# A change to a kernel

A Trainium2 kernel in Tile. Each change is traced through the code before it is run; then its result is given, and at the end why.

## The inputs

From the reference program:

~~~python
D_MODEL = 1024
BATCH = 1
SEQ = 512
DEPTH = 2
CTX_LEN = 256
GRID_W = 64
Q_BLOCK = 128
ROPE_BASE = 10000.0
HEAD_DIM = 64
N_BRANCH = 4
BRANCH_W = D_MODEL // N_BRANCH
MLA_HEADS = 4
MLA_Q_LORA = D_MODEL // 4
MLA_KV_LORA = D_MODEL // 8
MLA_NOPE = 64
MLA_ROPE = 32
MLA_V = 64
MLA_SCALE = (MLA_NOPE + MLA_ROPE) ** -0.5
RWKV_HEADS = 4
RWKV_N = 64
RWKV_DECAY_LORA = 64
RWKV_AAA_LORA = 64
RWKV_GN_EPS = 64e-5
RWKV_DECAY_SCALE = math.exp(-0.5)
RWKV_SPLITS = (BRANCH_W, BRANCH_W, BRANCH_W,
               RWKV_DECAY_LORA, RWKV_DECAY_LORA, RWKV_AAA_LORA, RWKV_AAA_LORA)
RWKV_SHIFT_W = sum(RWKV_SPLITS)
GQA_Q_HEADS = 4
GQA_KV_HEADS = 2
GQA_SCALE = HEAD_DIM ** -0.5
DIFF_HEADS = 4
DIFF_D = 32
DIFF_V = 64
DIFF_SCALE = DIFF_D ** -0.5
ALPHA = (2 * DEPTH) ** 0.25
BETA = (8 * DEPTH) ** -0.25
IN_W = sum(IN_SPLITS)
kernel_name = "hybrid_mla_rwkv7_gqa_diffattn_dit"
~~~

The reference program's inputs, by name, type and shape:

~~~text
x: float32 [1, 512, 1024]
c: float32 [1, 1024]
ctx: float32 [1, 256, 1024]
c_ctx: float32 [1024]
ada_w: float32 [2, 1024, 3072]
ada_b: float32 [2, 3072]
in_w: float32 [2, 1024, 7840]
mla_q_norm: float32 [2, 256]
mla_w_uq: float32 [2, 256, 384]
mla_kv_norm: float32 [2, 128]
mla_w_ukv: float32 [2, 128, 512]
rwkv_mu: float32 [2, 2, 1024]
rwkv_w0: float32 [2, 2, 256]
rwkv_w_up: float32 [2, 2, 64, 256]
rwkv_a0: float32 [2, 2, 256]
rwkv_a_up: float32 [2, 2, 64, 256]
rwkv_k_k: float32 [2, 256]
rwkv_k_a: float32 [2, 256]
rwkv_r_k: float32 [2, 256]
rwkv_gn_w: float32 [2, 256]
rwkv_gn_b: float32 [2, 256]
gqa_q_norm: float32 [2, 64]
gqa_k_norm: float32 [2, 64]
diff_lambda: float32 [2, 4, 32]
diff_subln: float32 [2, 64]
merge_b: float32 [2, 4096]
branch_w: float32 [2, 4, 256, 1024]
out_w: float32 [2, 1024, 1024]
ln_g: float32 [2, 1024]
ln_b: float32 [2, 1024]
~~~

## The kernel

This version passes the check below. Parts that the changes do not touch are left out, as marked.

~~~python
import math
from contextlib import ExitStack
import numpy as np
import concourse.bass as bass
import concourse.tile as tile
from concourse import mybir
from concourse._compat import with_exitstack
F32 = mybir.dt.float32
F32R = mybir.dt.float32r
I32 = mybir.dt.int32
BF16 = mybir.dt.bfloat16
AF = mybir.ActivationFunctionType
ALU = mybir.AluOpType
AX = mybir.AxisListType
DEPTH = 2
D = 1024
CTX = 256
LAT = 512
T = CTX + LAT
NT = T // 128
NCT = CTX // 128
GRID_W = 64
MLA_SCALE = 96 ** -0.5
GQA_SCALE = 64 ** -0.5
DIFF_SCALE = 32 ** -0.5
HALF_DECAY = 0.5 * math.exp(-0.5)
ALPHA = (2 * DEPTH) ** 0.25
GN_EPS = 64e-5
WCOLS = 1280
WBUFS = 5
NSLOT = (2, 2)
LEAD = (6, 1)
RATE = (1.0, 1.0)
FILL = ((0.8, 0.6, 1.0), (0.5, 0.4, 0.5))
QN = 256
GC = 2
def _cols():
# ... lines 38 to 46 left out
    b["wd"], b["ad"] = r(672 + 768, 128), r(672 + 896, 128)
    for i, o in enumerate((416, 1696, 2464, 3488)):
        b[f"og{i}"] = r(o, 256)
    for i in range(4):
# ... lines 51 to 53 left out
def _offsets():
    off, o = {}, 0
    for n, c in _cols().items():
        off[n] = (o, len(c))
        o += 8 * len(c) + (256 if n[:2] == "mg" else 0)
    return off, o
_PP = {}
# ... lines 61 to 65 left out
NPP = _o
_BC = {}
# ... lines 68 to 71 left out
NBC = _o
_BC_ATTN, _BC_RWKV = ("gqn", "gkn", "sub", "lam"), ("gnw", "gnb")
def _consts():
    c = {}
    row = np.repeat(np.arange(LAT // GRID_W), GRID_W).astype(np.float32)
    col = np.tile(np.arange(GRID_W), LAT // GRID_W).astype(np.float32)
# ... lines 78 to 101 left out
    c["sm0"] = np.tile(sm.reshape(1, 65 * GC), (128, 1))
# ... lines 103 to 109 left out
_ROPE = ("C64", "S64", "C32", "S32")
_ALWAYS = ("ident", "ones")
_MASKS = ("sm0", "sm1", "eye2", "gm0", "gm1") + tuple(f"lm{d}_{l}" for d in range(2) for l in range(6))
def _const_layout():
    lay, o = {}, 0
    c = _consts()
    groups = {"rope": _ROPE, "always": _ALWAYS, "masks": _MASKS,
              "rwkv": tuple(n for n in c if n not in _ROPE + _ALWAYS + _MASKS)}
    for g, names in groups.items():
        start = o
        for n in names:
            lay[n] = (g, o - start, c[n].shape[1])
            o += c[n].shape[1]
        groups[g] = (start, o - start, names)
    return lay, groups
def _prep(inp):
# ... lines 126 to 162 left out
    return {k: np.ascontiguousarray(v) for k, v in f.items()}
def run(gen):
    while True:
        try:
            next(gen)
        except StopIteration as e:
            return e.value
def beside(first, second, rate):
    due = 0.0
    for _ in first:
        due += rate
        while due >= 1:
            due -= 1
            next(second, None)
class _Kernel:
    def __init__(self, ctx, tc, a, out, tap):
# ... lines 179 to 181 left out
        pool = lambda name, bufs=1, **k: ctx.enter_context(tc.tile_pool(name=name, bufs=bufs, **k))
# ... lines 183 to 191 left out
    def t(self, pool, shape, tag, dt=F32, bufs=None):
        self.n += 1
        k = {} if bufs is None else {"bufs": bufs}
        return pool.tile(shape, dt, tag=tag, name=f"{tag}_{self.n}", **k)
    def tap(self, name, ap):
        if self.tap_fn is not None:
            self.tap_fn(self, name, ap)
    def psum(self, **tags):
        st = ExitStack()
        self.ps = {}
        for k, (banks, bufs) in tags.items():
            self.ps[k] = (banks, st.enter_context(
                self.tc.tile_pool(name=f"ps{k}{self.n}", bufs=bufs, space=bass.MemoryType.PSUM)))
        return st
    def with_bank(self, gen, tag):
        while True:
            keep, self.ps["A"] = self.ps["A"], self.ps[tag]
            try:
                next(gen)
            except StopIteration:
                return
            finally:
                self.ps["A"] = keep
            yield
    def P(self, tag):
        banks, pool = self.ps[tag]
        return self.t(pool, [128, banks, 512] if banks > 1 else [128, 512], "ps")
    def rsqrt(self, y, a, shape):
        v = self.nc.vector
        v.tensor_scalar(out=y.bitcast(I32), in0=a.bitcast(I32), scalar1=1, scalar2=None, op0=ALU.logical_shift_right)
        v.tensor_scalar(out=y.bitcast(I32), in0=y.bitcast(I32), scalar1=-1.0, scalar2=float(0x5F3759DF),
                        op0=ALU.mult, op1=ALU.add)
        u = self.t(self.sp, shape, "rsq", bufs=4)
        for _ in range(3):
            v.tensor_tensor(out=u, in0=y, in1=y, op=ALU.mult)
            v.scalar_tensor_tensor(out=u, in0=u, scalar=-0.5, in1=a, op0=ALU.mult, op1=ALU.mult)
            v.scalar_tensor_tensor(out=y, in0=u, scalar=1.5, in1=y, op0=ALU.add, op1=ALU.mult)
# ... lines 229 to 246 left out
    def mm3(self, outs, lh, ll, rh, rl, first, last):
        for p, (w, x) in enumerate(((lh, rh), (lh, rl), (ll, rh))):
            for o, s in outs:
                self.nc.tensor.matmul(o, lhsT=w, rhs=x[:, s] if s is not None else x,
                                      start=first and p == 0, stop=last and p == 2)
    def layer_norm_stats(self, st, eps):
        v = self.nc.vector
        mv = self.t(self.sp, [128, 2], "lnmv", bufs=4)
        v.bn_aggr(out=mv, in_=st)
        ve = self.t(self.sp, [128, 1], "lnve")
        v.tensor_scalar(out=ve, in0=mv[:, 1:2], scalar1=eps, scalar2=None, op0=ALU.add)
        rs = self.t(self.sp, [128, 1], "lnrs", bufs=4)
        self.rsqrt(rs, ve, [128, 1])
        return mv[:, 0:1], rs
# ... lines 261 to 274 left out
    def load_group(self, group, pool):
        lay, groups = _const_layout()
        o, n, names = groups[group]
        ct = self.t(pool, [128, n], "cst" + group, bufs=1)
        (self.nc.sync if group == "always" else self.nc.scalar).dma_start(out=ct, in_=self.a["cst"][:, o:o + n])
        for k in names:
            self.c[k] = ct[:, lay[k][1]:lay[k][1] + lay[k][2]]
    def load_masks(self, pool):
        lay, groups = _const_layout()
        o, n, names = groups["masks"]
        ct = self.t(pool, [128, n], "cstmasks", BF16, bufs=1)
        for i in range(0, n, 1024):
            raw = self.t(self.wp, [128, WCOLS], "wx", bufs=WBUFS)
            m = min(1024, n - i)
            self.nc.scalar.dma_start(out=raw[:, :m], in_=self.a["cst"][:, o + i:o + i + m])
            self.nc.scalar.activation(out=ct[:, i:i + m], in_=raw[:, :m], func=AF.Copy)
        for k in names:
            self.c[k] = ct[:, lay[k][1]:lay[k][1] + lay[k][2]]
    def layer_vectors(self, l):
        nc = self.nc
        pp = self.t(self.cp, [128, NPP], "pp", bufs=2)
        nc.sync.dma_start(out=pp, in_=self.a["pp"][l])
        return {k: pp[:, o:o + w] for k, (o, w) in _PP.items()}
    def load_rows(self, l, names, pool):
        a, b = _BC[names[0]][0], sum(_BC[names[-1]])
        bc = self.t(pool, [128, b - a], "bc", bufs=1)
        self.nc.scalar.dma_start(out=bc, in_=self.a["bc"][l][a:b].partition_broadcast(128))
        self.bc = {k: bc[:, _BC[k][0] - a:sum(_BC[k]) - a] for k in names}
    def new_ada(self):
        return self.t(self.cp, [128, 24, 2], "ada", bufs=2)
    def ada(self, l, ad, pp, pool, blocks, ahead=None):
        nc = self.nc
        for b in blocks:
            ps = self.P("A")
            for q in range(4):
                c = (b * 4 + q) * 1024
                if ahead is None:
                    yield from self.take_w()
                    w = self.t(self.wp, [128, WCOLS], "wx", bufs=WBUFS)
                else:
                    w = self.t(ahead[0], [128, 1024], "adaw", bufs=ahead[1])
                nc.sync.dma_start(out=w[:, :1024], in_=self.a["adaw"][l][:, c:c + 1024])
                for k in range(2):
                    nc.tensor.matmul(ps[:2], lhsT=self.cc[:, 2 * q + k], rhs=w[:, k * 512:k * 512 + 512],
                                     start=q == 0 and k == 0, stop=q == 3 and k == 1)
                self.wbusy = False
                yield
            row = self.t(pool, [128, 772], "rawsh", bufs=1)
            nc.scalar.activation(out=row[:2, :512], in_=ps[:2], func=AF.Copy)
            ps = self.P("A")
            for j in range(4):
                nc.tensor.transpose(ps[:, 2 * j:2 * j + 2], row[:2, j * 128:(j + 1) * 128], self.ident[:2, :2])
            yield
            for j in range(4):
                jj = 4 * b + j
                nc.vector.tensor_scalar(out=ad[:, jj], in0=ps[:, 2 * j:2 * j + 2], scalar1=pp["ada_b"][:, jj:jj + 1],
                                        scalar2=1.0 if jj < 16 and jj % 2 == 0 else 0.0, op0=ALU.add, op1=ALU.add)
    def gate_rows(self, ad, seg):
        nc = self.nc
        g = self.t(self.hp, [128, 1024], f"gate{seg}", bufs=1)
        for h in range(2):
            ps = self.P("A")
            for k in range(4):
                nc.tensor.matmul(ps[:, k * 128:k * 128 + 128], lhsT=ad[:, 16 + 4 * h + k, seg:seg + 1].to_broadcast([128, 128]),
                                 rhs=self.ident, start=True, stop=True)
            nc.scalar.activation(out=g[:, 512 * h:512 * h + 512], in_=ps, func=AF.Copy)
        return g
# ... lines 342 to 355 left out
    def normalise_all(self, xs, pool):
        nc, v = self.nc, self.nc.vector
        mv = self.t(pool, [128, NT, 2], "mv", bufs=1)
        for t, x in enumerate(xs):
            st = self.t(self.sp, [128, 2, 6], "lnst")
            for i in range(2):
# ... lines 362 to 366 left out
        v.scalar_tensor_tensor(out=nb, in0=mv[:, :, 0], scalar=-1.0, in1=r, op0=ALU.mult, op1=ALU.mult)
        for t, x in enumerate(xs):
            if t % 2:
                v.tensor_scalar(out=x, in0=x, scalar1=r[:, t:t + 1], scalar2=nb[:, t:t + 1], op0=ALU.mult, op1=ALU.add)
            else:
                nc.scalar.activation(out=x, in_=x, func=AF.Identity, scale=r[:, t:t + 1], bias=nb[:, t:t + 1])
    def make_xhat(self, d, xn, ad, mp):
        nc = self.nc
        m = self.t(mp, [128, T], "mt", bufs=3)
        for tt in self.parts(range(NT)):
            ps, w = self.tok_T(lambda t: xn[t][:, d * 128:(d + 1) * 128], 128, tt, "A")
# ... lines 378 to 393 left out
    def take_w(self):
        yield
        while self.wbusy:
            yield
        self.wbusy = True
    @staticmethod
    def cuts(mode):
        return {"even": [slice(0, 384), slice(384, T)], "seg": [slice(0, CTX), slice(CTX, T)], "lat": [slice(CTX, T)]}[mode]
# ... lines 402 to 418 left out
    def m_block(self, l, name, toks, use):
# ... lines 420 to 428 left out
        for i in range(0, len(toks), per):
            ps = self.P("A")
            tt = toks[i:i + per]
            for k, (hi, lo) in enumerate(pieces):
                for j, t in enumerate(tt):
                    s = slice(t * 128, t * 128 + 128)
                    for p, (x, w) in enumerate(((self.xh, hi), (self.xh, lo), (self.xl, hi))):
                        self.nc.tensor.matmul(ps[:, j * n:j * n + n], lhsT=x[k][:, s], rhs=w,
                                              start=k == 0 and p == 0 and j == 0,
                                              stop=k == 7 and p == 2 and j == len(tt) - 1)
                if k % 2 and k < 7:
                    yield
            for j, t in enumerate(tt):
                use(t, ps[:, j * n:j * n + n])
            if i + per < len(toks):
                yield
        self.wbusy = False
    def m_stream(self, l, name, toks, use):
# ... lines 447 to 457 left out
        for k0 in range(0, 8, kt):
            nk = min(kt, 8 - k0)
            hi, lo = self.w_split(self.a["inw"][l][:, off + k0 * n:off + (k0 + nk) * n], nk * n, eng=self.nc.vector)
            for k in range(k0, k0 + nk):
                c = slice((k - k0) * n, (k - k0) * n + n)
                for (ps, head, tail), t in zip(spots, toks):
                    s = slice(t * 128, t * 128 + 128)
                    for p, (x, w) in enumerate(((self.xh, hi), (self.xh, lo), (self.xl, hi))):
                        self.nc.tensor.matmul(ps, lhsT=x[k][:, s], rhs=w[:, c], start=k == 0 and p == 0 and head,
                                              stop=k == 7 and p == 2 and (tail or t == toks[-1]))
        for (ps, _, _), t in zip(spots, toks):
            use(t, ps)
    def scr(self, n):
        return self.t(self.ep, [128, T], "E")[:, :n]
    def rope(self, x, nh, n):
        v = self.nc.vector
        h = n // 2
        C = self.c[f"C{n}"].rearrange("p (t d) -> p t d", t=4)
        S = self.c[f"S{n}"].rearrange("p (t d) -> p t d", t=4)
        for a in range(0, 4, 2):
            xt = x[:, a:a + 2]
            bro = lambda ap: ap[:, a:a + 2].unsqueeze(2).to_broadcast([128, 2, nh, ap.shape[-1]])
            w = self.scr(2 * nh * n).rearrange("p (t h d) -> p t h d", t=2, h=nh)
            v.tensor_tensor(out=w[..., :h], in0=xt[..., h:], in1=bro(S[..., :h]), op=ALU.mult)
            v.tensor_tensor(out=w[..., h:], in0=xt[..., :h], in1=bro(S[..., h:]), op=ALU.mult)
            self.nc.gpsimd.tensor_tensor(out=xt, in0=xt, in1=bro(C), op=ALU.mult)
            v.tensor_tensor(out=xt, in0=xt, in1=w, op=ALU.add)
    def tok_T(self, src, n, toks, tag):
        ps = self.P(tag)
        for i, t in enumerate(toks):
            self.nc.tensor.transpose(ps[:n, i * 128:i * 128 + 128], src(t), self.ident)
        return ps[:n, :len(toks) * 128], slice(toks[0] * 128, (toks[-1] + 1) * 128)
    @staticmethod
    def parts(toks):
        return [p for p in ([t for t in toks if t < NCT], [t for t in toks if t >= NCT]) if p]
    def operand(self, src, n, toks, kind):
        nc = self.nc
        g = {"mla": 1, "gq": 2, "gk": 2, "dq": 3, "dk": 3}[kind]
        if g > 1:
            a, b = toks[0], toks[-1] + 1
            dup = self.t(self.ep, [128, T], "E").rearrange("p (t c) -> p t c", t=NT)
            nc.scalar.activation(out=dup[:, a:b, :g * n].rearrange("p t (g c) -> p t g c", g=g),
                                 in_=src(slice(a, b)).unsqueeze(2).to_broadcast([128, b - a, g, n]), func=AF.Copy)
            m = g * n
            src = lambda t: dup[:, t, :m]
        n *= g
        hi = self.t(self.qp, [128, T], "qk", F32R)
        lo = self.t(self.qp, [128, T], "qk", F32R) if kind in ("mla", "gq") else hi
        r = {"mla": slice(0, n), "gq": slice(0, n), "gk": slice(64, 128), "dq": slice(32, 64), "dk": slice(64, 96)}[kind]
        for tt in self.parts(toks):
            ps, s = self.tok_T(src, n, tt, "T")
            nc.scalar.activation(out=hi[:n, s], in_=ps, func=AF.Copy)
            nc.vector.tensor_tensor(out=lo[r, s], in0=ps[r], in1=hi[r, s].bitcast(F32), op=ALU.subtract)
            yield
        return (hi,) if lo is hi else (hi, lo)
    @staticmethod
    def halves(ap, like):
        return ap.rearrange("p (h c) -> p h c", h=2) if len(like.shape) == 3 else ap
    def scores(self, passes, t, den):
        nc = self.nc
        q = slice(t * 128, t * 128 + 128)
        ctx = t < NCT
        ps = self.P("S")
        sp = [(ps[:, 0, :CTX], slice(0, CTX))] if ctx else \
            [(ps[:, h, :384], slice(384 * h, 384 * h + 384)) for h in range(2)]
        for i, (qt, kt, n) in enumerate(passes):
            for o, s in sp:
                nc.tensor.matmul(o, lhsT=qt[:n, q], rhs=kt[:n, s], start=i == 0, stop=i == len(passes) - 1)
        v = ps[:, 0, :CTX] if ctx else ps[:, :, :384]
        nm = self.t(self.sp, [128, 1], "nmax", bufs=4)
        nc.vector.tensor_reduce(out=nm, in_=v, axis=AX.X if ctx else AX.XY, op=ALU.max, negate=True)
        e = self.t(self.ep, [128, T], "E")
        n = CTX if ctx else T
        nc.scalar.activation(out=self.halves(e[:, :n], v), in_=v, func=AF.Exp, bias=nm, accum_out=den)
        return e
    def values(self, es, den, tt, v2, O, col):
# ... lines 534 to 538 left out
        def turned(k0):
            pt = self.P("T")
            for k in range(g):
                for i, e in enumerate(es):
                    c = k * n + i * 128
                    nc.tensor.transpose(pt[:, c:c + 128], e[:, (k0 + k) * 128:(k0 + k) * 128 + 128], self.ident)
            hi = self.t(self.ep, [128, 512], "PH", F32R, bufs=2)
            lo = self.t(self.ep, [128, 512], "PL", F32R, bufs=2)
            nc.scalar.activation(out=hi, in_=pt, func=AF.Copy)
            nc.vector.tensor_tensor(out=lo, in0=pt, in1=hi.bitcast(F32), op=ALU.subtract)
            return hi, lo
# ... lines 550 to 572 left out
        yield
    def attention(self, qt, O, operands, score, v2):
        units = [range(t, t + QN // 128) for t in range(qt[0], NT, QN // 128)]
        ops, es, at = [], [], dict(scored=0, units=0, valued=0)
        def first():
            for h in range(4):
                while h > at["scored"] + 1:
                    yield
                ops.append((yield from operands(h)))
        def second():
            for h in range(4):
                while not ops:
                    yield
                op = ops.pop(0)
                for tt in units:
                    while at["units"] - at["valued"] >= 2:
                        yield
                    at["units"] += 1
                    den = self.t(self.sp, [128, len(tt)], "den", bufs=4)
                    e = []
                    for i, t in enumerate(tt):
                        e.append((yield from score(op, t, den[:, i:i + 1])))
                        yield
                    es.append((e, den, tt))
                at["scored"] += 1
        def third():
            for h in range(4):
                for _ in units:
                    while not es:
                        yield
                    yield from self.values(*es.pop(0), lambda k: v2(k, h), O, h * 64)
                    at["valued"] += 1
        gens = [third(), second(), first()]
        while gens:
            for g in list(gens):
                if next(g, 0) == 0:
                    gens.remove(g)
            yield
    def split_values(self, V2, t, src, nh, scale=None):
        nc = self.nc
        hi, lo = V2[:, t, :, :64], V2[:, t, :, 64:]
        if scale is None:
            nc.scalar.activation(out=hi, in_=src, func=AF.Copy)
            nc.vector.tensor_tensor(out=lo, in0=src, in1=hi.bitcast(F32), op=ALU.subtract)
        else:
            nc.scalar.activation(out=hi, in_=src, func=AF.Copy, scale=scale)
            nc.vector.scalar_tensor_tensor(out=lo, in0=src, scalar=scale, in1=hi.bitcast(F32),
                                           op0=ALU.mult, op1=ALU.subtract)
    def sum_sq(self, sqs, toks, mean, eps, scale, tag):
        nc = self.nc
        ps = self.P("A")
        for t in toks:
            for i, s in enumerate(sqs):
                nc.tensor.matmul(ps[:, t:t + 1], lhsT=s[:, t * 128:t * 128 + 128], rhs=self.c["ones"],
                                 start=i == 0, stop=i == len(sqs) - 1)
# ... lines 628 to 635 left out
    def latent(self, l, name, gain, lat, sq):
        nc = self.nc
        hi = self.t(self.qp, [128, T], "qk", F32R)
        lo = self.t(self.qp, [128, T], "qk", F32R)
        def use(ps, s):
            nc.scalar.activation(out=sq[:, s], in_=ps, func=AF.Square)
            nc.scalar.activation(out=hi[:, s], in_=ps, func=AF.Copy, scale=gain)
            nc.vector.scalar_tensor_tensor(out=lo[:, s], in0=ps, scalar=gain, in1=hi[:, s].bitcast(F32),
                                           op0=ALU.mult, op1=ALU.subtract)
        run(self.t_block(l, name, "lat" if lat else "even", use))
        return hi, lo
    def up_proj(self, w, n, hl, toks, use):
        nc = self.nc
        wh, wl = self.w_split(w, len(hl) * n)
        for t in toks:
            o = self.P("A")[:, :n]
            s = slice(t * 128, t * 128 + 128)
            for c, (h, lo) in enumerate(hl):
                ws = slice(c * n, c * n + n)
                for p, (x, ww) in enumerate(((h, wh), (h, wl), (lo, wh))):
                    nc.tensor.matmul(o, lhsT=x[:, s], rhs=ww[:, ws], start=c == 0 and p == 0,
                                     stop=c == len(hl) - 1 and p == 2)
            use(t, o)
    def mla_proj(self, l, qt, kr):
        nc = self.nc
        last = l == DEPTH - 1
        toks = range(NT)
        Qs = self.t(self.ap, [128, NT, 384], "Qs", bufs=1)
        Ks = self.t(self.ap, [128, NT, 384], "Ks", bufs=1).rearrange("p t (h c) -> p t h c", h=4)
        V2 = self.t(self.ap, [128, NT, 4, 128], "V2", F32R, bufs=1)
        sq = [self.scr(T) for _ in range(2)]
        ql = [self.latent(l, f"q{i}", self.pp["qn"][:, i:i + 1], last, sq[i]) for i in range(2)]
        rq = self.sum_sq(sq, qt, 256, 1e-6, MLA_SCALE, "rq")
        self.up_proj(self.a["wuq"][l], 384, ql, qt,
                     lambda t, o: nc.scalar.activation(out=Qs[:, t], in_=o, func=AF.Copy, scale=rq[:, t:t + 1]))
        sq = self.scr(T)
        kl = self.latent(l, "kv", self.pp["kvn"], False, sq)
        rk = self.sum_sq([sq], toks, 128, 1e-6, 1.0, "rkv")
        def use(t, o):
            o = o.rearrange("p (h c) -> p h c", h=4)
            nc.scalar.activation(out=Ks[:, t, :, :64], in_=o[..., :64], func=AF.Copy, scale=rk[:, t:t + 1])
            self.split_values(V2, t, o[..., 64:], 4, rk[:, t:t + 1])
        self.up_proj(self.a["wukv"][l], 512, [kl], toks, use)
        self.rope(Qs.rearrange("p t (h c) -> p t h c", h=4)[:, NCT:, :, 64:], 4, 32)
        self.rope(kr[:, NCT:].unsqueeze(2), 1, 32)
        nc.vector.tensor_copy(Ks[:, :, :, 64:], kr.unsqueeze(2).to_broadcast([128, NT, 4, 32]))
        return Qs, Ks, V2
    def mla_attn(self, qt, O, Qs, Ks, V2):
        def operands(h):
            q, ql = yield from self.operand(lambda t: Qs[:, t, h * 96:(h + 1) * 96], 96, qt, "mla")
            k, kl = yield from self.operand(lambda t: Ks[:, t, h], 96, range(NT), "mla")
            return [(q, k, 96), (q, kl, 96), (ql, k, 96)]
        return self.attention(qt, O, operands, self.score, lambda k, h: V2[:, k, h])
    def score(self, op, t, den):
        return self.scores(op, t, den)
        yield
    def head_rms(self, x, nh, toks, scale, eps):
        nc = self.nc
        k = len(toks)
        a, b = toks[0], toks[-1] + 1
        m = self.t(self.sp, [128, k * nh], "hm")
        for i in range(0, k, k // 2):
            n = k // 2 * nh
            sq = self.scr(n * 64)
            nc.scalar.activation(out=sq.rearrange("p (t c) -> p t c", t=k // 2), in_=x[:, a + i:a + i + k // 2], func=AF.Square)
            nc.vector.tensor_reduce(out=m[:, i * nh:i * nh + n], in_=sq.rearrange("p (h d) -> p h d", d=64), axis=AX.X, op=ALU.add)
        nc.vector.tensor_scalar(out=m, in0=m, scalar1=1.0 / 64, scalar2=eps, op0=ALU.mult, op1=ALU.add)
        r = self.t(self.sp, [128, k * nh], "hr", bufs=3)
        self.rsqrt(r, m, [128, k * nh])
        if scale != 1.0:
            nc.vector.tensor_scalar(out=r, in0=r, scalar1=scale, scalar2=None, op0=ALU.mult)
        return r
    def scale_heads(self, x, nh, toks, r, g, eng):
        a, b = toks[0], toks[-1] + 1
        shape = [128, b - a, nh, 64]
        xv = x[:, a:b].rearrange("p t (h d) -> p t h d", h=nh)
        r = r.rearrange("p (t h) -> p t h", h=nh).unsqueeze(3).to_broadcast(shape)
        self.nc.vector.tensor_tensor(out=xv, in0=xv, in1=r, op=ALU.mult)
        eng.tensor_tensor(out=xv, in0=xv, in1=self.bc[g].unsqueeze(1).unsqueeze(1).to_broadcast(shape), op=ALU.mult)
    def gkv_proj(self, l):
        nc = self.nc
        toks = range(NT)
        Ks = self.t(self.ap, [128, NT, 384], "Ks", bufs=1)[:, :, :128]
        V2 = self.t(self.ap, [128, NT, 4, 128], "V2", F32R, bufs=1)[:, :, :2]
        kr = self.t(self.ap, [128, NT, 32], "kr", bufs=1)
        def use(t, o):
            nc.vector.tensor_copy(kr[:, t], o[:, 256:])
            nc.scalar.activation(out=Ks[:, t], in_=o[:, :128], func=AF.Copy)
            self.split_values(V2, t, o[:, 128:256].rearrange("p (h d) -> p h d", h=2), 2)
        self.m_stream(l, "gkv", toks, use)
        r = self.head_rms(Ks, 2, toks, 1.0, 1e-6)
        self.scale_heads(Ks, 2, toks, r, "gkn", nc.vector)
        self.rope(Ks[:, NCT:].rearrange("p t (h d) -> p t h d", h=2), 2, 64)
        return Ks, V2, kr
    def gq_proj(self, l, qt):
        nc = self.nc
        Qs = self.t(self.ap, [128, NT, 384], "Qs", bufs=1)[:, :, :256]
        self.m_stream(l, "gq", qt, lambda t, o: nc.scalar.activation(out=Qs[:, t], in_=o, func=AF.Copy))
        r = self.head_rms(Qs, 4, qt, GQA_SCALE, 1e-6)
        self.scale_heads(Qs, 4, qt, r, "gqn", nc.vector)
        self.rope(Qs[:, NCT:].rearrange("p t (h d) -> p t h d", h=4), 4, 64)
        return Qs
    def gqa_attn(self, qt, O, Qs, Ks, V2):
        keys = {}
        def operands(h):
            kv = h // 2
            if h % 2 == 0:
                (keys[kv],) = yield from self.operand(lambda t: Ks[:, t, kv * 64:(kv + 1) * 64], 64, range(NT), "gk")
            q, ql = yield from self.operand(lambda t: Qs[:, t, h * 64:(h + 1) * 64], 64, qt, "gq")
            return [(q, keys[kv], 128), (ql, keys[kv], 128)]
        return self.attention(qt, O, operands, self.score, lambda k, h: V2[:, k, h // 2])
    def diff_proj(self, l, qt):
        nc = self.nc
        toks = range(NT)
        Qs = self.t(self.ap, [128, NT, 384], "Qs", bufs=1)[:, :, :256]
        Ks = self.t(self.ap, [128, NT, 384], "Ks", bufs=1)[:, :, :256]
        V2 = self.t(self.ap, [128, NT, 4, 128], "V2", F32R, bufs=1)
        self.m_stream(l, "dk", toks, lambda t, o: nc.scalar.activation(out=Ks[:, t], in_=o, func=AF.Copy))
        self.m_stream(l, "dq", qt, lambda t, o: nc.scalar.activation(out=Qs[:, t], in_=o, func=AF.Copy, scale=DIFF_SCALE))
        self.m_stream(l, "dv", toks, lambda t, o: self.split_values(V2, t, o.rearrange("p (h d) -> p h d", h=4), 4))
        for x in (Ks, Qs):
            self.rope(x[:, NCT:].rearrange("p t (h d) -> p t h d", h=8), 8, 32)
        return Qs, Ks, V2
    def diff_attn(self, l, qt, O, Qs, Ks, V2):
        nc = self.nc
        toks = range(NT)
        lam_init = 0.8 - 0.6 * math.exp(-0.3 * l)
        lm = self.bc["lam"].rearrange("p (a b d) -> p a b d", a=2, b=2)
        pr = self.t(self.sp, [128, 2, 32], "lmp")
        nc.vector.tensor_tensor(out=pr, in0=lm[:, :, 0], in1=lm[:, :, 1], op=ALU.mult)
        ls = self.t(self.sp, [128, 2], "lms")
        nc.vector.tensor_reduce(out=ls, in_=pr, axis=AX.X, op=ALU.add)
        nc.scalar.activation(out=ls, in_=ls, func=AF.Exp)
        nlam = self.t(self.sp, [128, 1], "nlam")
        nc.vector.tensor_tensor(out=nlam, in0=ls[:, 1:2], in1=ls[:, 0:1], op=ALU.subtract)
        nc.vector.tensor_scalar(out=nlam, in0=nlam, scalar1=-lam_init, scalar2=None, op0=ALU.add)
        def operands(h):
            ops = []
            for s in (2 * h, 2 * h + 1):
                (k,) = yield from self.operand(lambda t: Ks[:, t, s * 32:(s + 1) * 32], 32, toks, "dk")
                (q,) = yield from self.operand(lambda t: Qs[:, t, s * 32:(s + 1) * 32], 32, qt, "dq")
                ops.append([(q, k, 96)])
            return ops
        def score(ops, t, den):
            n = CTX if t < NCT else T
            e1 = self.scores(ops[0], t, den)
            yield
            d2 = self.t(self.sp, [128, 1], "den2", bufs=4)
            e2 = self.scores(ops[1], t, d2)
            nc.vector.reciprocal(d2, d2)
            nc.vector.scalar_tensor_tensor(out=d2, in0=d2, scalar=den, in1=nlam, op0=ALU.mult, op1=ALU.mult)
            nc.vector.scalar_tensor_tensor(out=e1[:, :n], in0=e2[:, :n], scalar=d2, in1=e1[:, :n],
                                           op0=ALU.mult, op1=ALU.add)
            return e1
        yield from self.attention(qt, O, operands, score, lambda k, h: V2[:, k, h])
        r = self.head_rms(O, 4, qt, 1.0 - lam_init, 1e-5)
        self.scale_heads(O, 4, qt, r, "sub", nc.gpsimd)
    @staticmethod
    def po(t):
        return 1 + 128 * t if t < NCT else 3 + 128 * t
    def shifted(self, l, name, idx, tag):
        nc = self.nc
        raw = self.t(self.fp, [128, 772], "rawsh", bufs=1)
        for a, b in ((0, 1), (257, 259), (771, 772)):
            nc.gpsimd.memset(raw[:, a:b], 0.0)
        def use(ps, s):
            a = 1 if s.start == 0 else 259
            nc.scalar.activation(out=raw[:, a:a + s.stop - s.start], in_=ps, func=AF.Copy)
        yield from self.t_block(l, name, "seg", use)
        o = self.t(self.ip, [128, 772], tag)
        nc.vector.tensor_scalar(out=o, in0=raw, scalar1=self.mu0[:, idx:idx + 1], scalar2=None, op0=ALU.mult)
        mid = o[:, 1:771]
        nc.vector.scalar_tensor_tensor(out=mid, in0=raw[:, 0:770], scalar=self.pp["mup"][:, idx:idx + 1], in1=mid,
                                       op0=ALU.mult, op1=ALU.add)
        nc.vector.scalar_tensor_tensor(out=mid, in0=raw[:, 2:772], scalar=self.pp["mun"][:, idx:idx + 1], in1=mid,
                                       op0=ALU.mult, op1=ALU.add)
        return o
    def rwkv_inputs(self, l):
        v, pp = self.nc.vector, self.pp
        small = lambda n, w: self.t(self.ip, [128, w], n)
        self.mu0 = small("mu0", 8)
        v.tensor_tensor(out=self.mu0, in0=pp["mup"], in1=pp["mun"], op=ALU.add)
        v.tensor_scalar(out=self.mu0, in0=self.mu0, scalar1=-1.0, scalar2=1.0, op0=ALU.mult, op1=ALU.add)
        self.hw0, self.ha0, self.c1, self.c2 = small("hw0", 4), small("ha0", 4), small("c1", 2), small("c2", 2)
        v.tensor_scalar(out=self.hw0, in0=pp["w0"], scalar1=0.5, scalar2=None, op0=ALU.mult)
        v.tensor_scalar(out=self.ha0, in0=pp["a0"], scalar1=0.5, scalar2=None, op0=ALU.mult)
        v.tensor_scalar(out=self.c2, in0=pp["ka"], scalar1=0.5, scalar2=None, op0=ALU.mult)
        v.tensor_scalar(out=self.c1, in0=self.c2, scalar1=-1.0, scalar2=1.0, op0=ALU.mult, op1=ALU.add)
# ... lines 824 to 842 left out
    def key_norm(self, k, hp):
        nc, v = self.nc, self.nc.vector
        sq = self.t(self.fp, [128, 772], "rawsh", bufs=1)
        nc.scalar.activation(out=sq, in_=k, func=AF.Square, scale=self.nkk[:, hp:hp + 1])
        ps = self.P("A")
        for t in range(NT):
            nc.tensor.matmul(ps[:, 2 * t:2 * t + 2], lhsT=sq[:, self.po(t):self.po(t) + 128], rhs=self.bones,
                             start=True, stop=True)
        ss = self.t(self.sp, [128, 2 * NT], "kss")
        v.tensor_scalar(out=ss, in0=ps[:, :2 * NT], scalar1=1e-12, scalar2=None, op0=ALU.add)
        self.rsqrt(self.krs[:, 2 * NT * hp:2 * NT * (hp + 1)], ss, [128, 2 * NT])
    def rwkv_setup(self):
        self.lora = {}
        for n in ("wup", "aup"):
            w = self.t(self.rp, [128, 2, 128], n, bufs=1)
            self.nc.gpsimd.memset(w, 0.0)
            self.lora[n] = w
        self.krz = []
        for i in range(self.nslot):
            z = self.t(self.rp, [128, GC, 2, 2, 64], f"krz{i}", bufs=1)
            self.nc.gpsimd.memset(z, 0.0)
            self.krz.append(z)
        self.nkrz = 0
    def rwkv(self, l, O, new, need_ctx):
# ... lines 867 to 875 left out
        for hp in range(2):
# ... lines 877 to 893 left out
            YT = self.t(self.rp, [128, T], "YT", bufs=1)
# ... lines 895 to 900 left out
            S = {}
            for d in range(2):
                S[d] = self.t(self.rp, [128, 64], f"S{d}", bufs=2)
                gp.memset(S[d], 0.0)
            todo = [(d, g) for gg in zip(*order) for d, g in enumerate(gg)]
            prep, ready, scan = [], {0: [], 1: []}, {0: None, 1: None}
            def prepare(d, g):
                st = {}
                yield from self.rwkv_prepare(env, d, g, st)
                ready[d].append((g, st))
            def step(x):
                try:
                    next(x)
                    return True
                except StopIteration:
                    return False
            held = 0
            while todo or held:
# ... lines 919 to 921 left out
                for d in range(2):
                    if scan[d] is None and ready[d]:
                        g, st = ready[d].pop(0)
                        scan[d] = self.rwkv_chunks(env, d, g, st, S)
                    if scan[d] is not None and not step(scan[d]):
# ... lines 927 to 930 left out
            if hp == 0:
                Y = O[1] = new()
# ... lines 933 to 939 left out
            for tt in self.parts(toks):
                a, b, n, w = tt[0], tt[-1] + 1, 2 * len(tt), 128 * len(tt)
                psy, psk = self.P("B"), self.P("B")
                for i, t in enumerate(tt):
                    nc.tensor.transpose(psy[:, i * 128:i * 128 + 128], YT[:, t * 128:t * 128 + 128], self.ident)
                for i, t in enumerate(tt):
                    nc.tensor.transpose(psk[:, i * 128:i * 128 + 128], ks[:, self.po(t):self.po(t) + 128], self.ident)
                g3 = lambda ap: ap.rearrange("p (h d) -> p h d", d=64)
# ... lines 948 to 967 left out
    def rwkv_prepare(self, env, d, g, st):
        nc, v, sc, gp = self.nc, self.nc.vector, self.nc.scalar, self.nc.gpsimd
        c, hp = self.c, env["hp"]
        W = 64 * GC
# ... lines 972 to 977 left out
        H = [slice(0, 64), slice(64, 128)]
# ... lines 979 to 996 left out
        P = self.t(self.rp, [128, GC, 65], "P", bufs=self.nslot)
# ... lines 998 to 1001 left out
        KR = self.krz[self.nkrz % self.nslot]
# ... lines 1003 to 1006 left out
        BK = self.t(self.rp, [128, GC, 3, 64], "BK", bufs=2)
# ... lines 1008 to 1022 left out
        G = []
# ... lines 1024 to 1033 left out
        Z = self.t(self.rp, [128, GC, 64], "Z", bufs=self.nslot)
# ... lines 1035 to 1041 left out
        BT = self.t(self.rp, [128, 2, GC, 64], "BT", bufs=self.nslot)
        SV = self.t(self.rp, [128, GC, 2, 64], "SV", bufs=self.nslot)
        AV = self.t(self.rp, [128, GC, 64], "AV", bufs=self.nslot)
        for lev in range(1, 6):
            X = tmp(64)
# ... lines 1047 to 1051 left out
            M = tmp(64)
            v.tensor_tensor(out=M, in0=p3(ps), in1=b4(f"lm{d}_{lev}"), op=ALU.mult)
            yield
            if lev in (1, 2):
# ... lines 1056 to 1060 left out
                sc.activation(out=f4(BT[:, h]), in_=ps[:, :W], func=AF.Copy)
            elif lev == 3:
                ps = self.P("B")
                for i in range(GC):
# ... lines 1065 to 1067 left out
                for h in range(2):
                    sc.activation(out=SV[H[1 - h], :, h], in_=p3(ps)[H[1 - h]], func=AF.Copy)
            elif lev == 4:
                ps = self.P("B")
                for i in range(GC):
# ... lines 1073 to 1083 left out
    def rwkv_chunks(self, env, d, g, st, S):
        nc, v, sc = self.nc, self.nc.vector, self.nc.scalar
        H = [slice(0, 64), slice(64, 128)]
        KR, G, BT, SV, AV, Z, P, end = (st[k] for k in ("KR", "G", "BT", "SV", "AV", "Z", "P", "end"))
        W = 64 * GC
# ... lines 1089 to 1122 left out
    def gate(self, th, g):
        self.nc.scalar.activation(out=th, in_=g, func=AF.Tanh, scale=0.5)
        self.nc.vector.scalar_tensor_tensor(out=th, in0=th, scalar=1.0, in1=g, op0=ALU.add, op1=ALU.mult)
    def out_gate(self, l, i, O, toks, pool):
        def use(t, g):
            th = self.t(pool, [128, 256], "oth", bufs=1)
            self.gate(th, g)
            self.nc.gpsimd.tensor_tensor(out=O[:, t], in0=O[:, t], in1=th, op=ALU.mult)
        yield from self.m_block(l, f"og{i}", toks, use)
    def merge_tanh(self, out, pg, i, j):
        self.nc.scalar.activation(out=out, in_=pg, func=AF.Tanh, scale=0.5, bias=self.hmb[:, i * 8 + j:i * 8 + j + 1])
    def early_gates(self, l, i, toks, new, pool):
        base, n = toks[0] * 128, len(toks) * 128
        G = new()
        yield from self.m_block(l, f"og{i}", toks, lambda t, g: self.gate(G[:, t], g))
        th = new().rearrange("p t c -> p (t c)")
        ths = [th[:, j * n:(j + 1) * n] for j in range(NT * 256 // n)]
        ths += [self.t(pool, [128, n], f"eg{j}", bufs=1) for j in range(len(ths), 8)]
        for j in range(8):
            def use(pg, s, bh, bl):
                self.merge_tanh(ths[j][:, s.start - base:s.stop - base], pg, i, j)
            yield from self.t_block(l, f"mg{i}_{j}", "even" if len(toks) == NT else "lat", use)
        return G, ths
    def merge(self, l, i, O, toks, y, first, early=None):
        nc = self.nc
        base, n = toks[0] * 128, len(toks) * 128
        mode = "even" if len(toks) == NT else "lat"
        cut = lambda s: slice(s.start - base, s.stop - base)
        oh, ol = [], []
        for c in range(2):
            h = self.t(self.mp, [128, n], "oT", F32R, bufs=4)
            lo = self.t(self.mp, [128, n], "oT", F32R, bufs=4)
            for tt in self.parts(toks):
                ps, s = self.tok_T(lambda t: O[:, t, c * 128:(c + 1) * 128], 128, tt, "A")
                s = cut(s)
                nc.scalar.activation(out=h[:, s], in_=ps, func=AF.Copy)
                nc.vector.tensor_tensor(out=lo[:, s], in0=ps, in1=h[:, s].bitcast(F32), op=ALU.subtract)
            oh.append(h)
            ol.append(lo)
        def project(j, s, bh, bl, tanh):
            s = cut(s)
            pb = self.P("A")[:, :s.stop - s.start]
            for c in range(2):
                w = slice(c * 128, c * 128 + 128)
                self.mm3([(pb, s)], bh[:, w], bl[:, w], oh[c], ol[c], c == 0, c == 1)
            th = tanh(s)
            if first:
                nc.vector.scalar_tensor_tensor(out=y[j][:, s], in0=th, scalar=1.0, in1=pb, op0=ALU.add, op1=ALU.mult)
            else:
                nc.vector.scalar_tensor_tensor(out=th, in0=th, scalar=1.0, in1=pb, op0=ALU.add, op1=ALU.mult)
                eng = nc.gpsimd if early is None or j % 2 else nc.vector
                eng.tensor_tensor(out=y[j][:, s], in0=y[j][:, s], in1=th, op=ALU.add)
        if early is not None:
            for j in range(8):
                if j % 4 == 0:
                    o, w = _offsets()[0][f"mg{i}_{j}"]
                    src = self.a["inw"][l][:, o:o + 4 * (8 * w + 256)].rearrange("p (j c) -> p j c", j=4)[:, :, 8 * w:]
                    wh, wl = self.w_split(src, 1024)
                w = slice(j % 4 * 256, j % 4 * 256 + 256)
                for s in self.cuts(mode):
                    project(j, s, wh[:, w], wl[:, w], lambda s: early[j][:, s])
                yield
            return
        for j in range(8):
            def use(pg, s, bh, bl):
                def tanh(_):
                    th = self.t(self.mp, [128, 384 if mode == "even" else 512], "mth", bufs=2)[:, :s.stop - s.start]
                    self.merge_tanh(th, pg, i, j)
                    return th
                project(j, s, bh, bl, tanh)
            yield from self.t_block(l, f"mg{i}_{j}", mode, use)
    def out_operands(self, y, n):
        nc = self.nc
        yh, yl = [], []
        for j in range(8):
            a = self.t(self.xp, [128, T], "xh", F32R)[:, :n]
            b = self.t(self.xp, [128, T], "xh", F32R)[:, :n]
            nc.scalar.activation(out=a, in_=y[j], func=AF.Copy, scale=0.25)
            nc.vector.scalar_tensor_tensor(out=b, in0=y[j], scalar=0.25, in1=a.bitcast(F32),
                                           op0=ALU.mult, op1=ALU.subtract)
            yh.append(a)
            yl.append(b)
        return yh, yl
    def out_weights(self, l, hf, pool):
        ws = []
        for k0 in range(0, 8, 2):
            o = (hf * 8 + k0) * 512
            wh, wl = self.w_split(self.a["outw"][l][:, o:o + 1024], 1024, (pool, f"ow{hf}", 4))
            ws += [(wh[:, i:i + 512], wl[:, i:i + 512]) for i in (0, 512)]
        return ws
# ... lines 1213 to 1233 left out
def _run_layers(K, only=None):
    nc, tc = K.nc, K.tc
    vec = K.load_consts()
    mk = lambda name, bufs=1: tc.tile_pool(name=name, bufs=bufs)
    ad = K.new_ada()
    with mk("xn0") as xp0, K.psum(A=(1, 8)):
        xn = []
        for t in range(NT):
            x = K.t(xp0, [128, 1024], "xn", bufs=NT)
            nc.sync.dma_start(out=x, in_=K.a["xin"][t * 128:(t + 1) * 128])
            xn.append(x)
        K.normalise_all(xn, xp0)
        K.xh, K.xl = [], []
        for b in range(4):
            run(K.ada(0, ad, vec, xp0, [b], (xp0, 12)))
            for d in (2 * b, 2 * b + 1):
                K.make_xhat(d, xn, ad, xp0)
    for l in range(DEPTH):
        last = l == DEPTH - 1
        qt = range(NCT, NT) if last else range(NT)
        K.pp = vec
        O = {}
        newO = lambda: K.t(K.op, [128, NT, 256], "O")
        nxt = {}
        right = ExitStack()
        mkr = lambda name: right.enter_context(tc.tile_pool(name=name, bufs=1, side="right"))
        K.ip = mkr(f"ri{l}")
        def fill():
            yield from K.rwkv_inputs(l)
            if l == 0:
                yield from K.ada(0, ad, vec, K.fp, range(4, 6))
            if not last:
                nxt["vec"] = K.layer_vectors(l + 1)
                nxt["ad"] = K.new_ada()
                yield from K.ada(l + 1, nxt["ad"], nxt["vec"], K.fp, range(4))
            for i in (2, 0):
                while i not in ready:
                    yield
                yield from K.out_gate(l, i, O[i], qt, K.fp)
        ready = set()
        with mk(f"qk{l}", 8) as K.qp, mk(f"ep{l}", 5) as K.ep, mk(f"at{l}") as K.ap, mk(f"fl{l}") as K.fp, \
                K.psum(S=(2, 2), T=(1, 2), F=(1, 1), O=(1, 1)):
            K.ps["A"] = K.ps["T"]
            K.load_group("rope", K.ap)
            K.load_rows(l, _BC_ATTN, K.ap)
            filler = K.with_bank(fill(), "F")
            def free():
                while K.wbusy:
                    next(filler, None)
            Kg, Vg, kr = K.gkv_proj(l)
            Qg = K.gq_proj(l, qt)
            O[2] = newO()
            beside(K.gqa_attn(qt, O[2], Qg, Kg, Vg), filler, FILL[l][0])
            free()
            ready.add(2)
            m = K.mla_proj(l, qt, kr)
            O[0] = newO()
            beside(K.mla_attn(qt, O[0], *m), filler, FILL[l][1])
            free()
            ready.add(0)
            dd = K.diff_proj(l, qt)
            O[3] = newO()
            beside(K.diff_attn(l, qt, O[3], *dd), filler, FILL[l][2])
            run(filler)
        for i in (0, 2, 3):
            K.tap(f"o{i}_{l}", O[i])
        if only == "attn":
            return
        left = ExitStack()
        yp = left.enter_context(mk(f"y{l}"))
        y = [K.t(yp, [128, len(qt) * 128], f"y{j}") for j in range(8)]
        K.rp = mkr(f"rw{l}")
        K.nslot = NSLOT[l]
        with mk(f"mg{l}") as K.mp, K.psum(A=(1, 4), B=(1, 3), Y=(1, 1)):
            early = [None, None]
            def merges():
                for i in (0, 2, 3):
                    yield from K.merge(l, i, O[i], qt, y, i == 0)
                    if i == 0:
                        yield from K.out_gate(l, 3, O[3], qt, K.mp)
                if last:
                    while 1 not in O:
                        yield
                    early[:] = yield from K.early_gates(l, 1, qt, newO, K.mp)
                    half = lambda ap: ap[:, NCT:, :128]
                    nc.gpsimd.tensor_tensor(out=half(O[1]), in0=half(O[1]), in1=half(early[0]), op=ALU.mult)
            def scan():
                gen = K.rwkv(l, O, newO, not last)
                while True:
                    with tc.high_priority():
                        if next(gen, 0) == 0:
                            return
                    yield
            rest = merges()
            beside(scan(), rest, RATE[l])
            run(rest)
            K.tap(f"o1_{l}", O[1])
            right.close()
            if only == "mix":
                left.close()
                return
            K.hp = mkr(f"h{l}")
            h = {}
            for t in qt:
                h[t] = K.t(K.hp, [128, 1024], f"h{t}")
                nc.gpsimd.dma_start(out=h[t], in_=K.a["xin"][t * 128:(t + 1) * 128] if l == 0 else
                                    K.xs[t * 128:(t + 1) * 128])
            g = K.t(K.hp, [128, 1024], "lng")
            nc.scalar.dma_start(out=g, in_=K.a["lng"][l].partition_broadcast(128))
            b = K.t(K.hp, [128, 1024], "lnb")
            nc.scalar.dma_start(out=b, in_=K.a["lnb"][l].partition_broadcast(128))
            gates = {s: K.gate_rows(ad, s) for s in ((1,) if last else (0, 1))}
            if last:
# ... lines 1347 to 1349 left out
            else:
                run(K.out_gate(l, 1, O[1], qt, K.mp))
            run(K.merge(l, 1, O[1], qt, y, False, early[1]))
        with K.psum(A=(1, 8)):
            ys = K.out_operands(y, len(qt) * 128)
# ... lines 1355 to 1358 left out
            def first(t, st):
                K.normalise(h[t], 1e-5, st, g, b)
                nc.sync.dma_start(out=K.out[(t - NCT) * 128:(t - NCT + 1) * 128] if last else
                                  K.xs[t * 128:(t + 1) * 128], in_=h[t])
            def second(t):
                if not last:
                    K.normalise(h[t], 1e-6)
# ... lines 1366 to 1382 left out
def tile_kernel(ctx, tc, a, out, tap=None, only=None):
    K = _Kernel(ctx, tc, a, out, tap)
    _run_layers(K, only)
def kernel(**inputs):
    import concourse.bacc as _bacc
    import concourse.tile as _tile
    from concourse.bass_utils import run_bass_kernel_spmd as _run
    arrays = _prep(inputs)
    nc = _bacc.Bacc("TRN2", target_bir_lowering=False, num_devices=1)
    a = {k: nc.dram_tensor(f"in_{k}_dram", v.shape, F32, kind="ExternalInput").ap() for k, v in arrays.items()}
    out = nc.dram_tensor("out_0_dram", (LAT, D), F32, kind="ExternalOutput").ap()
    with _tile.TileContext(nc) as tc:
        tile_kernel(tc, a, out)
    r = _run(nc, [{f"in_{k}_dram": v for k, v in arrays.items()}], core_ids=[0])
    return r.results[0]["out_0_dram"].reshape(1, LAT, D)
~~~

## The check

Each version is built for the chip and then run in the instruction-level simulator with its race detector on. The run must end, and the outputs must be finite and agree with the reference within bounds. A version can fail by a data race, a semaphore race, a deadlock, NaN or inf, wrong values, a read of memory that it has not written, or a refusal by the build. The simulator fills memory that was never written with NaN and refuses most reads of bytes that still belong to an earlier tile. Tile gives a tile its slot at its first write; tiles of one tag take their slots in the order in which the code first writes them, while other ready work may be reordered; a deadlock over slots is found when the kernel is built.

## Change 1, to the kernel above

~~~diff
--- before.py
+++ after.py
@@ -1266,7 +1266,7 @@
                 nxt["vec"] = K.layer_vectors(l + 1)
                 nxt["ad"] = K.new_ada()
                 yield from K.ada(l + 1, nxt["ad"], nxt["vec"], K.fp, range(4))
-            for i in (2, 0):
+            for i in (3, 2, 0):
                 while i not in ready:
                     yield
                 yield from K.out_gate(l, i, O[i], qt, K.fp)
@@ -1280,20 +1280,23 @@
             def free():
                 while K.wbusy:
                     next(filler, None)
-            Kg, Vg, kr = K.gkv_proj(l)
-            Qg = K.gq_proj(l, qt)
-            O[2] = newO()
-            beside(K.gqa_attn(qt, O[2], Qg, Kg, Vg), filler, FILL[l][0])
-            free()
-            ready.add(2)
-            m = K.mla_proj(l, qt, kr)
-            O[0] = newO()
-            beside(K.mla_attn(qt, O[0], *m), filler, FILL[l][1])
-            free()
-            ready.add(0)
-            dd = K.diff_proj(l, qt)
-            O[3] = newO()
-            beside(K.diff_attn(l, qt, O[3], *dd), filler, FILL[l][2])
+            for n, i in enumerate((3, 2, 0)):
+                if i == 3:
+                    m = K.diff_proj(l, qt)
+                    O[i] = newO()
+                    gen = K.diff_attn(l, qt, O[i], *m)
+                elif i == 2:
+                    Kg, Vg, kr = K.gkv_proj(l)
+                    Qg = K.gq_proj(l, qt)
+                    O[i] = newO()
+                    gen = K.gqa_attn(qt, O[i], Qg, Kg, Vg)
+                else:
+                    m = K.mla_proj(l, qt, kr)
+                    O[i] = newO()
+                    gen = K.mla_attn(qt, O[i], *m)
+                beside(gen, filler, FILL[l][n])
+                free()
+                ready.add(i)
             run(filler)
         for i in (0, 2, 3):
             K.tap(f"o{i}_{l}", O[i])
@@ -1307,10 +1310,8 @@
         with mk(f"mg{l}") as K.mp, K.psum(A=(1, 4), B=(1, 3), Y=(1, 1)):
             early = [None, None]
             def merges():
-                for i in (0, 2, 3):
-                    yield from K.merge(l, i, O[i], qt, y, i == 0)
-                    if i == 0:
-                        yield from K.out_gate(l, 3, O[3], qt, K.mp)
+                for i in (3, 2, 0):
+                    yield from K.merge(l, i, O[i], qt, y, i == 3)
                 if last:
                     while 1 not in O:
                         yield
~~~

### Trace

1. Hunks in order.
 - Filler list: `for i in (2, 0)` becomes `(3, 2, 0)`, so `out_gate(l, 3, ...)` is now traced with PSUM tag F and pool `K.fp` (tag `oth`).
 - Attention body: the order gqa, mla, diff becomes diff, gqa, mla. This touches tags `Qs`, `Ks`, `V2`, `kr`, `qk`, `E`, `O`, and `FILL[l][n]` by position. `free()` and `ready.add(i)` now also follow the last attention.
 - `merges`: the order 0, 2, 3 becomes 3, 2, 0, `first` is true for i == 3, and the `out_gate(l, 3)` call with `K.mp` is gone.

2. Filler list. Can it read O[3] too early? `while i not in ready: yield` holds it until `ready.add(3)`, which follows `beside(gen, filler, ...)` for n = 0. `beside` consumes all of `diff_attn`, including its closing `head_rms(O, 4, qt, ...)` and `scale_heads(..., "sub", nc.gpsimd)`. So the gate multiply `O[:, t] * th` is traced after them, and Tile turns the shared bytes into semaphore waits. On layer 1, `qt` is range(2, 6) both for the gate and for the columns written.

3. Can the filler never finish? Its waits run 3, 2, 0, and the `ready.add` calls come in the order 3, 2, 0. At trip n = 0 the filler may already stand at `while 3 not in ready`, where each `next` only yields. `beside` is driven by the attention and ends with it. After n = 2 all three are in `ready`, so `run(filler)` reaches StopIteration.

4. `free()` loops while `K.wbusy`. Could it spin on an exhausted filler or on one waiting for `ready`? Between projections only the filler sets `wbusy`, through `take_w`. `m_block` ends in `self.wbusy = False`, and `ada` clears the flag before its `yield`. While the filler waits for `ready` no gate holds the flag. The new third `free()` therefore drains at most one weight block. Before trip 0 the filler has not been stepped, so `diff_proj` starts with the flag clear, as `gkv_proj` did.

5. `kr`. `gkv_proj` allocates it with bufs=1 and fills `kr[:, t]` for six tokens; `mla_proj(l, qt, kr)` reads it at n = 2. The name is bound at n = 1, before use. `diff_proj` runs earlier and has no `kr` tile, so nothing takes that slot between writer and reader within the layer.

6. `Qs`, `Ks`, `V2` with bufs=1. The trips are diff (Ks 256 columns, Qs 256, V2 all four heads), gqa (Ks 128, Qs 256, V2 two heads), mla (full 384 and four heads). Each trip creates new tiles whose first writes wait for the release of the previous trip's. Does a later trip read columns that only the earlier one wrote? gqa operands read `Ks[:, t, kv * 64:...]`, at most column 127, and `V2[:, k, h // 2]`, heads 0 and 1, all written by `use`. mla writes `Ks[..., :64]` in `up_proj` and `[..., 64:]` by the copy from `kr`. No stale column is read.

7. Slots of `qk`, bufs 8. A diff head uses four tiles (two k, two q, since `lo` is `hi`). With `h > at["scored"] + 1` at most two heads are in hand: eight. gqa takes 1+2 and 2 per head pair. `latent` makes 4+2 and mla four per head. Each attention generator is consumed before the next projection is traced, so no old tile is read after a successor's first write. The neighbour pair gqa then mla is unchanged; the pairs mla-diff and next layer's gqa become diff-gqa and mla-diff, closed by the same tracing order.

8. Constants and rows. `diff_proj` needs `C32`, `S32`: `load_group("rope", K.ap)` precedes the loop. `lam`, `sub`, `gqn`, `gkn` come from one `load_rows(l, _BC_ATTN, K.ap)`. Could the filler replace `self.bc` before gqa reads `gkn`? The hidden part of `rwkv_inputs` is not printed, but in the old order `diff_attn` read `self.bc["lam"]` after the filler had run beside two attentions, so the mapping has to survive it.

9. PSUM during projections. `gkv` and `gq` `m_stream` now run when the filler may be paused with a bank live: `ada` clears `wbusy` between q = 0 and q = 3 while `ps` stays open in F, one buffer. The `spots` lines of `m_stream` are left out, so whether gkv touches F cannot be read. By size, six tokens of 288 columns need one bank each, six banks, and S (2x2), T and O hold 4+1+1 = 6 without F. The pool argument `T=(1, 2)` corrects that: T has two buffers, so there are seven banks outside F. F is not needed. The filler's own call is wrapped in `with_bank`, which restores `self.ps["A"]` to T in its `finally`, so projections using A do not land in F.

10. `merges`. y's first write must be a plain store: `merge(l, 3, ..., i == 3)` takes the `if first` branch and writes every y[j][:, s] over both cuts for j = 0..7. Then 2 and 0 add on GpSimd, all SBUF operands, which that engine may use. Branch 1 adds last with `False`. The weight names `mg{i}_{j}` and the `hmb` index follow i, so only the summation order changes.

11. Is O[3] gated exactly once? The old call in `merges` is removed and the filler's is completed by `run(filler)` before `K.mp` opens. O[2] and O[0] are likewise gated there. The factor applied by `gate` is the same for each branch, so `scale=0.25` in `out_operands` still fits.

12. Layer 1, `merges` reaches `while 1 not in O` a few steps sooner. Could the GpSimd product on `half(O[1])` be traced before the scan wrote columns 0..127? `O[1] = new()` stands at hp == 0, followed by the `parts(toks)` loop; whether yields lie between is in omitted lines. Before the product, `early_gates` must run an `m_block` with several yields and eight `t_block`s, each passing `take_w`, which yields at least once. At RATE 1.0 that is well over ten scan steps against a one-part loop. The old code could also enter there as soon as O[1] existed, so the margin is set by `early_gates`, which is untouched.

13. Slots of `O`. The pool's count is not printed. Per layer there are still three attention tiles, then O[1], and on layer 1 G and th after all three merges. The first-allocated tile, O[3], is now also the first merged, so slots free no later in allocation order. `K.mp` loses `oth` on layer 1 and `K.fp` already had it, so no pool grows.

14. Weighing. No certain fault was met. The riskiest new accesses are the gkv stream beside a paused filler (step 9), closed by bank count but with its lines unseen, and the gate on O[3] in the filler, closed by `while i not in ready` with `ready.add(i)` after `beside`. The forecast is that the reordered version should pass.

Verdict before the run: it passes the check (chance of passing: 83 in 100).

### Result

The version passed the check.

## Why change 1 passed

A near version read memory that it had not written, or went out of bounds:

~~~text
RuntimeError: Attempt to read data for sbuf tensor O_606_3122 (id: 424) accessed memory that's partially uninitialized
~~~

From that version to this one (the hunks that bear on the fault; 2 others are left out):

~~~diff
--- before.py
+++ after.py
@@ -681,10 +681,10 @@
         nc.vector.tensor_copy(Ks[:, :, :, 64:], kr.unsqueeze(2).to_broadcast([128, NT, 4, 32]))
         return Qs, Ks, V2
-    def mla_attn(self, qt, Qs, Ks, V2):
+    def mla_attn(self, qt, O, Qs, Ks, V2):
         def operands(h):
             q, ql = yield from self.operand(lambda t: Qs[:, t, h * 96:(h + 1) * 96], 96, qt, "mla")
             k, kl = yield from self.operand(lambda t: Ks[:, t, h], 96, range(NT), "mla")
             return [(q, k, 96), (q, kl, 96), (ql, k, 96)]
-        return self.attention(qt, self.aO, operands, self.score, lambda k, h: V2[:, k, h])
+        return self.attention(qt, O, operands, self.score, lambda k, h: V2[:, k, h])
     def score(self, op, t, den):
         return self.scores(op, t, den)
@@ -736,5 +736,5 @@
         self.rope(Qs[:, NCT:].rearrange("p t (h d) -> p t h d", h=4), 4, 64)
         return Qs
-    def gqa_attn(self, qt, Qs, Ks, V2):
+    def gqa_attn(self, qt, O, Qs, Ks, V2):
         keys = {}
         def operands(h):
@@ -744,5 +744,5 @@
             q, ql = yield from self.operand(lambda t: Qs[:, t, h * 64:(h + 1) * 64], 64, qt, "gq")
             return [(q, keys[kv], 128), (ql, keys[kv], 128)]
-        return self.attention(qt, self.aO, operands, self.score, lambda k, h: V2[:, k, h // 2])
+        return self.attention(qt, O, operands, self.score, lambda k, h: V2[:, k, h // 2])
     def diff_proj(self, l, qt):
         nc = self.nc
@@ -1285,11 +1284,15 @@
                 if i == 3:
                     m = K.diff_proj(l, qt)
-                    gen = K.diff_attn(l, qt, *m)
+                    O[i] = newO()
+                    gen = K.diff_attn(l, qt, O[i], *m)
                 elif i == 2:
                     Kg, Vg, kr = K.gkv_proj(l)
-                    gen = K.gqa_attn(qt, K.gq_proj(l, qt), Kg, Vg)
+                    Qg = K.gq_proj(l, qt)
+                    O[i] = newO()
+                    gen = K.gqa_attn(qt, O[i], Qg, Kg, Vg)
                 else:
-                    gen = K.mla_attn(qt, *K.mla_proj(l, qt, kr))
-                O[i] = K.aO = newO()
+                    m = K.mla_proj(l, qt, kr)
+                    O[i] = newO()
+                    gen = K.mla_attn(qt, O[i], *m)
                 beside(gen, filler, FILL[l][n])
                 free()
~~~

The change turns three written-out attention calls into one loop, so the easiest thing to break is which `O` tile each attention fills. `gqa_attn` and `mla_attn` have no `yield` in their own bodies, only in the nested `operands`, so they are plain functions: their `return self.attention(qt, O, ...)` evaluates its arguments at the call. Here `O[i] = newO()` stands before each call and `O[i]` is passed in, so writer, gate and merge share one tile.

The near version passed `self.aO` and set `O[i] = K.aO = newO()` after building `gen`. `diff_attn` is a generator; its lines in that version are not printed, but if it too read `self.aO`, it did so late and got its own tile. `gqa_attn` read it at the call, while it still named the tile of `O[3]`; `mla_attn` then got the tile of `O[2]`. No attention wrote `O[0]`, and `O[2]` was filled only later, by mla. The gate or merge of such a tile reads unwritten bytes, as the message on `O_606_3122` says; that it is `O[2]` or `O[0]` is likely, since the message names no branch. The deciding rule comes from the code, as Python evaluates it.

The moved gate is held by `while i not in ready` and by `ready.add(i)` after `beside`.

On a chip. No chip run of this version is shown, and a pass in the simulator leaves that open.

The trace in hindsight. The forecast was right. Step 2 decided it for the gate. No step asked when `gqa_attn` and `mla_attn` bind their `O` argument, the risk that the near version shows.

Step 7 is false in "the pairs mla-diff and next layer's gqa become diff-gqa and mla-diff": `qk{l}` opens anew per layer, so no pair crosses layers, and the order diff, gqa, mla has only the pairs diff-gqa and gqa-mla. Step 10 is false in "over both cuts" for layer 1: there `mode` is "lat", which has one cut; that one cut covers all of y's columns, so its conclusion holds.

Step 8 rested on the unseen part of `rwkv_inputs`, step 9 on `m_stream`'s left-out `spots`, step 12 on `t_block` and `rwkv`, and step 13 on the unprinted `O` pool count. The pass settles those doubts for this run of the checker.

To carry over. When separate calls are folded into a loop, check for each callee whether it is a plain function, which reads its arguments and attributes at the call, or a generator, whose arguments are also bound at the call but whose body reads attributes only from the first `next` on, and that the output tile is bound before that moment.
